# A change to a kernel

A Trainium2 kernel in raw Bass. Each change is traced through the code before it is run; then its result is given, and at the end why.

## The inputs

From the reference program:

~~~python
D_MODEL = 1024
BATCH = 1
SEQ = 128
DEPTH = 1
DEC_BATCH = 1
DEC_SEQ = 512
PAST_LEN = 256
GRID_W = 64
ATT_WIDTH = D_MODEL // 2
CONV_WIDTH = D_MODEL - ATT_WIDTH
HEAD_DIM = 64
N_ATT_HEADS = ATT_WIDTH // HEAD_DIM
CONV_K = 3
WIN_ROWS_MAX = 8
WIN_COLS = 16
COL_BLOCK = 16
KEY_SPAN = COL_BLOCK + WIN_COLS
N_COL_BLOCKS = GRID_W // COL_BLOCK
CTX_Q_BLOCK = 128
N_GROUPS = 4
EXPERTS_PER_GROUP = 4
N_EXPERTS = N_GROUPS * EXPERTS_PER_GROUP
TOP_K = 2
D_EXPERT = D_MODEL // 4
ALPHA = (2 * DEPTH) ** 0.25
BETA = (8 * DEPTH) ** -0.25
LN_EPS = 1e-5
NEG_INF = -1e30
kernel_name = "hybrid_natten_shortconv_hmoe_diffusion_step"
_drawn_inputs = setup_inputs
def setup_inputs(seed: int = 0) -> dict:
    key = jax.random.key(seed)
    ks = jax.random.split(key, 22)
    D = D_MODEL
    mix = ATT_WIDTH + CONV_WIDTH
    def nrm(k, shape, s):
        return s * jax.random.normal(k, shape, jnp.float32)
    return {
        "x_prompt": nrm(ks[0], (BATCH, SEQ, D), 1.0),
        "x_sample": nrm(ks[1], (DEC_BATCH, DEC_SEQ, D), 1.0),
        "cache_k": nrm(ks[2], (DEC_BATCH, DEPTH, N_ATT_HEADS, PAST_LEN, HEAD_DIM), 1.0),
        "cache_v": nrm(ks[3], (DEC_BATCH, DEPTH, N_ATT_HEADS, PAST_LEN, HEAD_DIM), 1.0),
        "c": nrm(ks[4], (DEC_BATCH, D), 1.0),
        "c_ctx": nrm(ks[5], (D,), 1.0),
        "w_ada": nrm(ks[6], (DEPTH, D, 6 * D), 0.5 * D ** -0.5),
        "b_ada": nrm(ks[7], (DEPTH, 6 * D), 0.02),
        "w_in": nrm(ks[8], (DEPTH, D, 3 * ATT_WIDTH + 3 * CONV_WIDTH), D ** -0.5),
        "conv_w": nrm(ks[9], (DEPTH, CONV_K, CONV_WIDTH), CONV_K ** -0.5),
        "rpb": nrm(ks[10], (DEPTH, N_ATT_HEADS, 2 * WIN_ROWS_MAX - 1, 2 * WIN_COLS - 1), 0.1),
        "w_out": nrm(ks[11], (DEPTH, mix, D), BETA * mix ** -0.5),
        "ln1_g": 1.0 + nrm(ks[12], (DEPTH, D), 0.02),
        "ln1_b": nrm(ks[13], (DEPTH, D), 0.02),
        "w_router_group": nrm(ks[14], (DEPTH, D, N_GROUPS), D ** -0.5),
        "b_router_group": nrm(ks[15], (DEPTH, N_GROUPS), 0.01),
        "w_router_expert": nrm(ks[16], (DEPTH, D, N_EXPERTS), D ** -0.5),
        "b_router_expert": nrm(ks[17], (DEPTH, N_EXPERTS), 0.01),
        "w_expert_in": nrm(ks[18], (DEPTH, N_EXPERTS, D, 2 * D_EXPERT), D ** -0.5),
        "w_expert_out": nrm(ks[19], (DEPTH, N_EXPERTS, D_EXPERT, D), BETA * D_EXPERT ** -0.5),
        "ln2_g": 1.0 + nrm(ks[20], (DEPTH, D), 0.02),
        "ln2_b": nrm(ks[21], (DEPTH, D), 0.02),
    }
def setup_inputs(seed=0):
    import zlib
    import numpy as np
    out = dict(_drawn_inputs(seed))
    spreads = {}
    factors = {'cache_k': 8.0,
     'cache_v': 6.845,
     'rpb': 64.0,
     'ln1_g': 2.789,
     'b_router_group': 159.06,
     'b_router_expert': 45.259,
     'ln2_g': 25.804,
     'ln2_b': 23.994,
     'ln1_b': 3.844}
    for name, (base, spread) in spreads.items():
        noise = np.random.default_rng([zlib.crc32(name.encode()), seed]).standard_normal(out[name].shape)
        drawn = base * np.exp(spread * noise) if base else spread * noise
        out[name] = __import__('jax').numpy.asarray(drawn.astype(out[name].dtype))
    for name, factor in factors.items():
        out[name] = (out[name] * factor).astype(out[name].dtype)
    return out
~~~

## The kernel

This version passes the check below. Parts that the changes do not touch are left out, as marked.

~~~python
import concourse.bass as bass
from concourse import mybir
from contextlib import ExitStack
def build(nc, ins, outs):
    fp32 = mybir.dt.float32
    fp32r = mybir.dt.float32r
    i32 = mybir.dt.int32
    ALU = mybir.AluOpType
    ACT = mybir.ActivationFunctionType
    AX = mybir.AxisListType
    NS = ins["x_sample"].shape[1]
    NP = ins["x_prompt"].shape[1]
    D = ins["x_sample"].shape[2]
    TOK = NS + NP
    P = 128
    KD = D // P
    NT = TOK // P
    TS = NS // P
    HEADS, PAST, DH = ins["cache_k"].shape[2:]
    AW = HEADS * DH
    HP = HEADS // 2
    GRID = 64
    ROWS = NS // GRID
    NB, CB, SPAN = 4, 16, 32
# ... lines 25 to 27 left out
    NE = ins["w_expert_in"].shape[1]
    NG = 4
    EG = NE // NG
    DE = ins["w_expert_out"].shape[2]
    CH = 512
# ... lines 33 to 35 left out
    CAP = P
    MORE = (2 * TOK) // CAP
    SLOTS = (NE + MORE) * CAP
    NA = 2 * 6
    RP0 = CB
# ... lines 41 to 52 stand in the diff
    C_CH = C_BACK + P
    C_COL = C_CH + NE + MORE + 1
    C_END = C_COL + P
    ctx = ExitStack()
    with ctx:
        def sb(name, shape, dt=fp32):
            return ctx.enter_context(nc.sbuf_tensor(name, shape, dt))
        def sem(name):
            return ctx.enter_context(nc.semaphore(name))
# ... lines 62 to 67 left out
        uni = sb("uni", [P, 11264])
        cond_r = sb("cond_r", [P, KD, 4], fp32r)
        const = sb("const", [P, C_END])
# ... lines 71 to 84 stand in the diff
        back = const[:, C_BACK:C_BACK + P]
        tri = const[:, C_TRI:C_TRI + P]
        mask3 = const[:, C_MASK:C_MASK + 3 * SPAN].rearrange("p (a k) -> p a k", a=3)
        def dram(name, shape, dt=fp32):
            return nc.dram_tensor(name, shape, dt, kind="Internal").ap()
        def dap(t, offset, pattern):
            return bass.AP(tensor=t.tensor, offset=offset, ap=pattern)
# ... lines 92 to 95 left out
        h2_dram = dram("h2_rows", (TOK, D))
# ... lines 97 to 123 left out
        ln1_g = uni[:, 3 * D:4 * D]
        ln1_b = uni[:, 4 * D:5 * D]
        h2_rows = uni[:, 5200:5200 + 2 * D].rearrange("p (b d) -> p b d", b=2)
# ... lines 127 to 141 stand in the diff
        aT_lo = act_lo[:, 2 * D:2 * D + 4 * P].rearrange("p (b k t) -> p b k t", b=2, k=2)
# ... lines 143 to 203 left out
        s_rpz = sem("rpb_pad_zeroed")
# ... lines 205 to 228 left out
        s_wrl = sem("router_weights_loaded")
# ... lines 230 to 240 left out
        s_h2c = sem("h2_T_ready")
# ... lines 242 to 253 stand in the diff
        s_hgt = sem("rows_transposed_for_expert")
# ... lines 255 to 271 left out
        s_ovg = sem("overflow_rows_gathered")
        s_ovs = sem("overflow_rows_stored")
        s_fv = sem("final_vectors_loaded")
        s_fy = [sem(f"final_rows_gathered_{n}") for n in range(NT)]
        s_fg = sem("first_rows_weighted")
# ... lines 277 to 306 left out
        T_ORDER = [NT - 1] + list(range(NT - 1))
# ... lines 308 to 310 left out
        def _(sp):
# ... lines 312 to 393 left out
            for n, t in enumerate(T_ORDER):
                sp.wait_ge(s_fin[n], 1)
                dst = outs["y_prompt"][0] if t == NT - 1 else outs["y_sample"][0][t * P:(t + 1) * P, :]
                sp.dma_start(dst, x1[:, t, :]).then_inc(s_done, 16)
# ... lines 398 to 400 left out
        def _(pool):
# ... lines 402 to 408 stand in the diff
            pool.dma_start(rp_dram, rp_pad[0:HEADS * DR, :]).then_inc(s_rp, 16)
            pool.wait_ge(s_rp, 32)
            for h in range(HEADS):
                for a in range(3):
                    src = dap(rp_dram, h * DR * RPW + RP0 - CB + 8 * a, [[1, CB], [RPW, DR], [1, SPAN]])
                    pool.dma_start(bias_t[CB * h:CB * h + CB, a, :, :], src).then_inc(s_bt, 16)
            pool.dma_start(ck_nat.rearrange("p a (h d) -> p a h d", h=HEADS)[:, 0],
                           ins["cache_k"][0, 0][:, 0:P, :].rearrange("h t d -> t h d")).then_inc(s_ck, 16)
# ... lines 417 to 425 stand in the diff
            pool.dma_start(bias_dram, bias_t.rearrange("p a r k -> p (a r k)")).then_inc(s_bd, 16)
            pool.wait_ge(s_bd, 16)
            def load_bias(h):
                if h >= 2:
                    pool.wait_ge(s_nm, NB * (h - 1))
                for a in range(3):
                    src = dap(bias_dram, h * CB * 3 * TW + a * TW,
# ... lines 433 to 445 left out
            for n, t in enumerate(T_ORDER):
                pool.wait_ge(s_xn, n + 1)
                nc.gpsimd.tensor_tensor(x1[:, t, :], x1[:, t, :], ln1_g, ALU.mult).then_inc(s_plc, 1)
                pool.wait_ge(s_h2, n + 1)
                pool.dma_start(h2_dram[t * P:(t + 1) * P, :], h2_rows[:, n % 2, :]).then_inc(s_h2s[n % 2], 16)
                pool.wait_ge(s_plc, n + 1)
                nc.gpsimd.tensor_tensor(x1[:, t, :], x1[:, t, :], ln1_b, ALU.add).then_inc(s_x1, 1)
            pool.wait_ge(s_lc, 1)
            pool.wait_ge(s_x1, NT)
# ... lines 455 to 462 stand in the diff
            for c in range(NE + 4):
                if c < NE:
                    if c >= 2:
                        pool.wait_ge(s_hgt, c - 1)
                    gather(c, c % 2, list_s[:, c:c + 1])
                if c >= 4:
# ... lines 469 to 481 stand in the diff
            for b in range(2):
                pool.wait_ge(s_yst[b], 16 * (NE // 2))
# ... lines 484 to 493 stand in the diff
                    pool.wait_ge(s_fv, 64)
                y1 = fin_y[:, n, 0, :]
                nc.gpsimd.tensor_tensor(y1, y1, fin_v[:, cond_of(T_ORDER[n]), :], ALU.mult).then_inc(s_fm, 1)
            def add_shift(n):
                pool.wait_ge(s_fw, n)
                xt = x1[:, T_ORDER[n], :]
                nc.gpsimd.tensor_tensor(xt, xt, fin_v[:, 3, :], ALU.add).then_inc(s_fin[n], 1)
# ... lines 501 to 511 left out
        def _(act):
# ... lines 513 to 663 left out
            def h2_copy(n):
                act.wait_ge(s_h2t, n + 1)
                if n >= 1:
                    act.wait_ge(s_lg, n)
                else:
                    act.wait_ge(s_mlo, HP + 1)
                nc.scalar.activation(h2_T[:, 0:4, :], PS[:, 4, :].rearrange("p (k t) -> p k t", k=4), ACT.Copy)
                nc.scalar.activation(h2_T[:, 4:8, :], PS[:, 5, :].rearrange("p (k t) -> p k t", k=4), ACT.Copy).then_inc(s_h2c, 1)
            def root(n):
                act.wait_ge(s_var, n + 1)
                nc.scalar.activation(std[:, n % 2:n % 2 + 1], mv[:, n % 2, 1:2], ACT.Sqrt, bias=eps).then_inc(s_std, 1)
            def normed(n):
                act.wait_ge(s_nb, n + 1)
                nc.scalar.activation(x1[:, T_ORDER[n], :], ln_t[:, n % 2, :], ACT.Identity, bias=nbias[:, n % 2:n % 2 + 1],
# ... lines 678 to 684 stand in the diff
            def expert_whi(e, h):
                b = e % 2
                if e < 2:
                    act.wait_ge(s_mo, NT)
                else:
                    act.wait_ge(s_hid, e - 1)
                act.wait_ge(s_raw[b][h], 16 * (NCH // 2 + e // 2 + 1))
                half = slice(h * 4 * CH, (h + 1) * 4 * CH)
                nc.scalar.activation(w_hi[:, b, half], raw[:, b, half], ACT.Copy).then_inc((s_whi, s_whp)[h], 1)
# ... lines 694 to 705 left out
            def half_tanh(c, b):
                act.wait_ge(s_hid, c + 1)
                nc.scalar.activation(sil[:, 0, :], PS[:, b, 0:DE], ACT.Tanh, scale=0.5).then_inc(s_ex, 1)
            def act_hi_copy(c, b):
                act.wait_ge(s_at, c + 1)
                nc.scalar.activation(aT_hi[:, b, :, :], PS[:, 4, 0:2 * P].rearrange("p (k t) -> p k t", k=2), ACT.Copy).then_inc(s_ahi, 1)
            def y_copy(c):
                b = c % 2
                act.wait_ge(s_y, c + 1)
# ... lines 715 to 727 stand in the diff
                    y_copy(c - 2)
# ... lines 729 to 742 left out
            with act.If(more > 0):
                act.wait_ge(s_yst[1], 16 * (NE // 2))
                with act.Fori(0, more) as i:
# ... lines 746 to 757 left out
                    nc.scalar.activation(wo_hi, raw_o[:, 1, :].rearrange("p (k n) -> p k n", k=2), ACT.Copy).then_inc(s_ohi, 1)
# ... lines 759 to 762 left out
                    nc.scalar.activation(y_sb[:, 1, :], PS[:, 6:8, :].rearrange("p a n -> p (a n)"), ACT.Copy).then_inc(s_ya, 1)
# ... lines 764 to 770 stand in the diff
            for n in range(NT):
# ... lines 772 to 780 left out
        def _(dve):
            chain = [0]
            def link(ins_):
                chain[0] += 1
                ins_.then_inc(s_dv, 1)
                dve.wait_ge(s_dv, chain[0])
# ... lines 787 to 931 left out
            def inverse(n):
                b = n % 2
                dve.wait_ge(s_std, n + 1)
                link(V.reciprocal(rstd[:, b:b + 1], std[:, b:b + 1]))
            def scaled(dst, src, n, g, b_):
# ... lines 937 to 944 stand in the diff
                    if n == 0:
                        dve.wait_ge(s_cache, 32)
                    link(V.tensor_scalar(lin_a[:, j, :], lin_a[:, j, :], 1.0, None, ALU.add))
# ... lines 948 to 957 left out
                V.tensor_tensor(row, PS[:, b:b + 2, :].rearrange("p a n -> p (a n)"), gate_a[:, j, :], ALU.mult).then_inc(s_mor, 1)
                dve.wait_ge(s_mor, n + 1)
                link(V.scalar_tensor_tensor(out=row, in0=x1[:, t, :], scalar=ALPHA, in1=row, op0=ALU.mult, op1=ALU.add))
                moments(row, n)
                inverse(n)
# ... lines 963 to 968 stand in the diff
                else:
                    dve.wait_ge(s_whp, e + 1)
# ... lines 971 to 1035 stand in the diff
            link(V.tensor_reduce(ov, above, AX.X, ALU.add))
            ends = rt[:, 1180:1180 + NE]
            steps = [ends, rt[:, 30:30 + NE]]
            src = ov
            for i in range(4):
                dst, w = steps[(i + 1) % 2], 1 << i
                V.tensor_copy(dst[:, 0:w], src[:, 0:w])
                link(V.tensor_tensor(dst[:, w:NE], src[:, w:NE], src[:, 0:NE - w], ALU.add))
                src = dst
# ... lines 1045 to 1074 stand in the diff
                                 const[:, C_IOTA:C_IOTA + MORE].unsqueeze(2).to_broadcast([P, MORE, NE]), ALU.is_le))
            link(V.tensor_reduce(over_f[:, 1:1 + MORE], le, AX.X, ALU.add))
# ... lines 1077 to 1084 stand in the diff
                                ALU.subtract).then_inc(s_olo, 1)
            def gathered_lo(c, b):
                dve.wait_ge(s_ghi, c + 1)
                V.tensor_tensor(hgT_lo[:, b, :, :], PS[:, 2:4, :].rearrange("p a (k t) -> p (a k) t", k=4),
                                hgT_hi[:, b, :, :].bitcast(fp32), ALU.subtract).then_inc(s_glo, 1)
            def silu_times_up(c, b):
# ... lines 1091 to 1096 left out
                V.scalar_tensor_tensor(out=sil[:, 2, :], in0=sil[:, 1, :], scalar=0.5, in1=PS[:, b, DE:2 * DE],
                                       op0=ALU.mult, op1=ALU.mult).then_inc(s_sl, 1)
            def act_lo_sub(c, b):
# ... lines 1100 to 1107 stand in the diff
                if c >= 1:
# ... lines 1109 to 1114 left out
                if c + 2 < NE:
# ... lines 1116 to 1121 stand in the diff
                    expert_wlo(i + NE, 1, 0)
                    expert_wlo(i + NE, 1, 1)
# ... lines 1124 to 1126 left out
                    act_lo_sub(i + NE, 1)
# ... lines 1128 to 1134 stand in the diff
                xt = x1[:, T_ORDER[n], :]
                link(V.scalar_tensor_tensor(out=xt, in0=xt, scalar=ALPHA, in1=fin_y[:, n, 0, :], op0=ALU.mult, op1=ALU.add))
# ... lines 1137 to 1158 left out
        def _(pe):
# ... lines 1160 to 1283 left out
            def values(u):
# ... lines 1285 to 1295 left out
                else:
# ... lines 1297 to 1299 left out
                    for j in range(4):
                        h = 2 * j + u - UNITS
                        mm = T.matmul(PS[r:r + DH, 6, j * P:(j + 1) * P], stage[:, 0, h * DH:(h + 1) * DH],
# ... lines 1303 to 1309 left out
            for u in range(NU + 3):
                if u < NU:
                    scores(u)
                if u == 1:
                    for m in range(HP):
                        mm = T.transpose(PS[:, 6, m * P:(m + 1) * P], kT[:, m, NS:TOK], ident)
# ... lines 1316 to 1322 left out
            def mix_out(n):
                t = T_ORDER[n]
                if n >= 2:
                    pe.wait_ge(s_mor, n - 1)
# ... lines 1327 to 1335 stand in the diff
            def turn_h2(n):
                pe.wait_ge(s_h2, n + 1)
                if n >= 1:
                    pe.wait_ge(s_h2c, n)
                for k in range(KD):
# ... lines 1341 to 1370 stand in the diff
                else:
                    pe.wait_ge(s_hg[b], 16 * (c // 2 + 1))
                if not isinstance(c, int) or c >= 1:
                    pe.wait_ge(s_glo, c)
                for k in range(KD):
                    mm = T.transpose(PS[:, 2 + k // 4, (k % 4) * P:(k % 4 + 1) * P], hg[:, b, k * P:(k + 1) * P], ident)
                mm.then_inc(s_hgt, 1)
            def up_half(c, b, h):
# ... lines 1379 to 1386 left out
                for k in range(4 * h, 4 * h + 4):
                    mm = three(PS[:, b, :], hgT_hi[:, b, k, :], hgT_lo[:, b, k, :], wh[:, k, :], wl[:, k, :], k == 0, k == KD - 1)
                if h == 1:
                    mm.then_inc(s_hid, 1)
            def down(c, b):
# ... lines 1392 to 1395 left out
                for h in range(2):
                    for k in range(2):
                        mm = three(PS[:, 6 + h, :], aT_hi[:, b, k, :], aT_lo[:, b, k, :], wo_hi[:, k, h * CH:(h + 1) * CH],
                                   wo_lo[:, k, h * CH:(h + 1) * CH], k == 0, k == 1)
                mm.then_inc(s_y, 1)
            def turn_act(c, b):
                pe.wait_ge(s_sl, 2 * c + 2)
                if not isinstance(c, int) or c >= 1:
                    pe.wait_ge(s_alo, c)
# ... lines 1405 to 1418 stand in the diff
                    turn_rows(c + 1, (c + 1) % 2)
# ... lines 1420 to 1432 left out
def constants():
    import numpy as np
    P, NE, CAP, NT, MORE, SPAN, CB, NS = 128, 16, 128, 5, 10, 32, 16, 8
    ident = np.eye(P, dtype=np.float32)
    tri = np.triu(np.ones((P, P), np.float32), 1)
# ... lines 1438 to 1440 left out
    for kind in range(3):
        key = k + (32, 8, 0)[kind]
        q = c + (48, 16, 0)[kind]
# ... lines 1444 to 1453 stand in the diff
_INS = ["x_prompt", "x_sample", "cache_k", "cache_v", "c", "c_ctx", "w_ada", "b_ada", "w_in", "conv_w", "rpb", "w_out",
        "ln1_g", "ln1_b", "w_router_group", "b_router_group", "w_router_expert", "b_router_expert", "w_expert_in",
# ... lines 1456 to 1458 left out
def kernel(**inputs):
# ... lines 1460 to 1464 left out
    arrays, ins, outs = {}, {}, {}
# ... lines 1466 to 1468 left out
    for name in _INS + ["const"]:
        a = arrays[f"in_{name}"]
        ins[name] = nc.dram_tensor(f"in_{name}", a.shape, _mybir.dt.from_np(a.dtype), kind="ExternalInput").ap()
    for name, shape in _OUTS:
        outs[name] = nc.dram_tensor(f"out_{name}", shape, _mybir.dt.float32, kind="ExternalOutput").ap()
# ... lines 1474 to 1476 left out
~~~

## The check

Each version is built for the chip and then run in the instruction-level simulator with its race detector on. The run must end, and the outputs must be finite and agree with the reference within bounds. A version can fail by a data race, a semaphore race, a deadlock, NaN or inf, wrong values, a read of memory that it has not written, or a refusal by the build. The simulator fills memory that was never written with NaN and refuses most reads of bytes that still belong to an earlier tile.

## Change 1, to the kernel above

~~~diff
--- before.py
+++ after.py
@@ -41,12 +41,15 @@
     RPW = 64
     DR = 2 * ROWS - 1
     TW = DR * SPAN
+    NR = 24
+    E_AT = 8
+    AWAY = 4096.0
     UNITS = 2 * HP * NB
     NU = UNITS + 2
     C_ID, C_TRI, C_MASK = 0, P, 2 * P
-    C_RANK = C_MASK + 3 * SPAN
-    C_E128 = C_RANK + NG
-    C_OVER = C_E128 + NE
+    C_GROUP = C_MASK + 3 * SPAN
+    C_NUM = C_GROUP + NE
+    C_OVER = C_NUM + NE
     C_TOK = C_OVER + NE
     C_IOTA = C_TOK + NT
     C_BACK = C_IOTA + MORE
@@ -71,14 +74,14 @@
         rows = sb("rows", [P, P])
         cols = sb("cols", [P, P])
         modc = sb("modc", [P, 6 * KD, 2])
-        wr = sb("wr", [P, KD, NG + NE])
-        logits = sb("logits", [P, NT, NG + NE])
+        wr = sb("wr", [P, KD, NR])
+        logits = sb("logits", [P, NT, NR])
         small = sb("small", [P, 96])
         gates = sb("gates", [P, 2, NT])
-        rb = sb("rb", [P, NG + NE])
+        rb = sb("rb", [P, NR])
         over_i = sb("over_i", [P, 1 + MORE], i32)
         over_col = sb("over_col", [P, 1], i32)
-        slot_i = sb("slot_i", [P, 2, NT], i32)
+        slot_i = sb("slot_i", [P, NT, 2], i32)
         PS = ctx.enter_context(nc.psum_tensor("PS", [P, 8, 512], fp32))
         ones = rows
         ident = const[:, C_ID:C_ID + P]
@@ -127,15 +130,29 @@
         ln_t = uni[:, 8 * D:10 * D].rearrange("p (b d) -> p b d", b=2)
         h2_T = uni[:, 10 * D:11 * D].rearrange("p (k t) -> p k t", k=KD)
         rt = uni[:, 9700:11264]
-        slot_hot = uni[:, 8192:8192 + 2 * NT * P].rearrange("p (i s) -> p i s", i=2 * NT)
-        chunk_ge = uni[:, 7248:7248 + 2 * NT * (NE + MORE + 1)].rearrange("p (i c) -> p i c", i=2 * NT)
-        chunk_tok = uni[:, 7520:7520 + 2 * NT * (NE + MORE)].rearrange("p (i c) -> p i c", i=2 * NT)
+        slot_hot = uni[:, 7248:7248 + 4 * P].rearrange("p (b c s) -> p b c s", b=2, c=2)
+        OH = uni[:, 7760:7760 + 2 * NT * NE].rearrange("p (t c e) -> p t c e", t=NT, c=2)
+        chunk_tok = uni[:, 7920:7920 + 4 * NE].rearrange("p (b c e) -> p b c e", b=2, c=2)
+        before = uni[:, 7984:7984 + 2 * NE].rearrange("p (b e) -> p b e", b=2)
+        both = uni[:, 8016:8016 + 2 * NE].rearrange("p (b e) -> p b e", b=2)
+        at_pos = uni[:, 8048:8048 + 2 * NE].rearrange("p (c e) -> p c e", c=2)
+        e_open = uni[:, 8080:8080 + NE]
+        g_top = uni[:, 8096:8096 + 8 * NT].rearrange("p (t j) -> p t j", t=NT)
+        e_top = uni[:, 8136:8136 + 8 * NT].rearrange("p (t j) -> p t j", t=NT)
+        g_at = uni[:, 8176:8184].bitcast(mybir.dt.uint32)
+        place = cols[:, 0:2 * NT].rearrange("p (t c) -> p t c", t=NT)
+        e_num = cols[:, 10:10 + 2 * NT].rearrange("p (t c) -> p t c", t=NT)
+        e_at = cols[:, 20:28].bitcast(mybir.dt.uint32)
+        g_num = cols[:, 28:29]
+        over_hot = uni[:, 8192:8192 + 2 * NT * P].rearrange("p (i s) -> p i s", i=2 * NT)
+        chunk_ge = uni[:, 7248:7248 + 2 * NT * (NE + MORE)].rearrange("p (i c) -> p i c", i=2 * NT)
+        over_tok = uni[:, 7520:7520 + 2 * NT * MORE].rearrange("p (i c) -> p i c", i=2 * NT)
         raw_o = uni[:, 0:2 * 2 * D].rearrange("p (b n) -> p b n", b=2)
         hg = uni[:, 4096:4096 + 2 * D].rearrange("p (b n) -> p b n", b=2)
         y_sb = uni[:, 6144:6144 + 2 * D].rearrange("p (b n) -> p b n", b=2)
         sil = uni[:, 8192:8192 + 3 * DE].rearrange("p (b n) -> p b n", b=3)
         list_s = uni[:, 9480:9480 + NE + MORE].bitcast(i32)
-        slot_f = uni[:, 9510:9510 + 2 * NT].rearrange("p (c t) -> p c t", c=2)
+        slot_f = uni[:, 9510:9510 + 2 * NT]
         hgT_hi = act_hi[:, 0:2 * D].rearrange("p (b k t) -> p b k t", b=2, k=KD)
         hgT_lo = act_lo[:, 0:2 * D].rearrange("p (b k t) -> p b k t", b=2, k=KD)
         aT_hi = act_hi[:, 2 * D:2 * D + 4 * P].rearrange("p (b k t) -> p b k t", b=2, k=2)
@@ -242,12 +259,16 @@
         s_rb = sem("router_biases_loaded")
         s_sl = sem("expert_silu_steps")
         s_lg = sem("logits_sum_ready")
-        s_one = sem("choices_ready")
-        s_pos = sem("positions_ready")
+        s_one = sem("choices_of_tile_ready")
+        s_plr = sem("places_of_tile_ready")
+        s_d12 = sem("gate_exponents_ready")
+        s_pos = sem("positions_of_tile_ready")
         s_slot = sem("slots_ready")
         s_gexp = sem("group_exp_ready")
-        s_hot = sem("list_one_hots_ready")
-        s_lt = sem("list_sums_ready")
+        s_hot = sem("overflow_one_hots_ready")
+        s_ls = sem("list_of_tile_added")
+        s_cnt = sem("counts_ready")
+        s_lt = sem("overflow_list_sums_ready")
         s_lc = sem("list_ready")
         s_rawo = [sem("raw_out_loaded_0"), sem("raw_out_loaded_1")]
         s_hg = [sem("rows_gathered_0"), sem("rows_gathered_1")]
@@ -402,7 +423,9 @@
             nc.gpsimd.memset(rows[:, :], 0.0).then_inc(s_rpz, 1)
             nc.gpsimd.memset(rp_pad, 0.0).then_inc(s_rpz, 1)
             nc.gpsimd.memset(eps, EPS).then_inc(s_rpz, 1)
-            pool.wait_ge(s_rpz, 3)
+            nc.gpsimd.memset(wr[:, :, NG:E_AT], 0.0).then_inc(s_rpz, 1)
+            nc.gpsimd.memset(rb[:, NG:E_AT], -3.0e38).then_inc(s_rpz, 1)
+            pool.wait_ge(s_rpz, 5)
             pool.dma_start(rp_pad[0:HEADS * DR, RP0:RP0 + 2 * CB - 1],
                            ins["rpb"][0].rearrange("h r c -> (h r) c")).then_inc(s_rp, 16)
             pool.wait_ge(s_rp, 16)
@@ -417,9 +440,9 @@
             pool.dma_start(ck_nat.rearrange("p a (h d) -> p a h d", h=HEADS)[:, 1],
                            ins["cache_k"][0, 0][:, P:2 * P, :].rearrange("h t d -> t h d")).then_inc(s_ck, 16)
             pool.dma_start(wr[:, :, 0:NG], ins["w_router_group"][0].rearrange("(k p) n -> p k n", p=P)).then_inc(s_wrl, 16)
-            pool.dma_start(wr[:, :, NG:NG + NE], ins["w_router_expert"][0].rearrange("(k p) n -> p k n", p=P)).then_inc(s_wrl, 16)
+            pool.dma_start(wr[:, :, E_AT:NR], ins["w_router_expert"][0].rearrange("(k p) n -> p k n", p=P)).then_inc(s_wrl, 16)
             pool.dma_start(rb[:, 0:NG], dap(ins["b_router_group"], 0, [[0, P], [1, NG]])).then_inc(s_rb, 16)
-            pool.dma_start(rb[:, NG:NG + NE], dap(ins["b_router_expert"], 0, [[0, P], [1, NE]])).then_inc(s_rb, 16)
+            pool.dma_start(rb[:, E_AT:NR], dap(ins["b_router_expert"], 0, [[0, P], [1, NE]])).then_inc(s_rb, 16)
             pool.wait_ge(s_rows, 1)
             nc.gpsimd.memset(ones[:, :], 1.0).then_inc(s_rpz, 1)
             pool.wait_ge(s_bm, 1)
@@ -455,8 +478,8 @@
             for b in range(2):
                 pool.wait_ge(s_h2s[b], 16 * (NT // 2 + 1 - b))
             def gather(c, b, col):
-                pool.indirect_dma_start(hg[:, b, :], None, h2_dram,
-                                        bass.IndirectOffsetOnAxis(ap=col, axis=0)).then_inc(s_hg[b], 16)
+                pool.indirect_dma_start(hg[:, b, :], None, h2_dram, bass.IndirectOffsetOnAxis(ap=col, axis=0),
+                                        bounds_check=TOK - 1, oob_is_err=False).then_inc(s_hg[b], 16)
             def store_rows(c):
                 pool.wait_ge(s_ya, c + 1)
                 pool.dma_start(y_dram[c * CAP:(c + 1) * CAP, :], y_sb[:, c % 2, :]).then_inc(s_yst[c % 2], 16)
@@ -469,13 +492,14 @@
                     store_rows(c - 4)
             more = overflow_chunks(pool)
             with pool.If(more > 0):
+                pool.wait_ge(s_lc, 2)
                 with pool.Fori(0, more) as i:
                     pool.wait_ge(s_hgt, i + NE)
                     nc.gpsimd.tensor_copy(over_col[:, :], list_s[:, bass.ds(i + NE, 1)]).then_inc(s_ovc, 1)
                     with pool.If(more > 0):
                         pool.wait_ge(s_ovc, i + 1)
-                    pool.indirect_dma_start(hg[:, 1, :], None, h2_dram,
-                                            bass.IndirectOffsetOnAxis(ap=over_col[:, 0:1], axis=0)).then_inc(s_ovg, 16)
+                    pool.indirect_dma_start(hg[:, 1, :], None, h2_dram, bass.IndirectOffsetOnAxis(ap=over_col[:, 0:1], axis=0),
+                                            bounds_check=TOK - 1, oob_is_err=False).then_inc(s_ovg, 16)
                     pool.wait_ge(s_ya, i + (NE + 1))
                     pool.dma_start(y_dram[bass.ds((i + NE) * CAP, CAP), :], y_sb[:, 1, :]).then_inc(s_ovs, 16)
                     pool.wait_ge(s_ovs, 16 * i + 16)
@@ -484,10 +508,9 @@
             pool.wait_ge(s_olo, NE)
             pool.wait_ge(s_slot, 1)
             def token_rows(n):
-                t = T_ORDER[n]
                 for c in range(2):
                     pool.indirect_dma_start(fin_y[:, n, c, :], None, y_dram,
-                                            bass.IndirectOffsetOnAxis(ap=slot_i[:, c, t:t + 1], axis=0)).then_inc(s_fy[n], 16)
+                                            bass.IndirectOffsetOnAxis(ap=slot_i[:, n, c:c + 1], axis=0)).then_inc(s_fy[n], 16)
             def gate_rows(n):
                 pool.wait_ge(s_fs, n + 1)
                 if n == 0:
@@ -678,7 +701,7 @@
                                      scale=rstd[:, n % 2:n % 2 + 1]).then_inc(s_xn, 1)
             root(0)
             normed(0)
-            for n in range(1, NT):
+            for n in range(1, NT - 1):
                 h2_copy(n - 1)
                 root(n)
                 normed(n)
@@ -715,13 +738,16 @@
                 if c >= 2:
                     act.wait_ge(s_yst[b], 16 * (c // 2))
                 nc.scalar.activation(y_sb[:, b, :], PS[:, 6:8, :].rearrange("p a n -> p (a n)"), ACT.Copy).then_inc(s_ya, 1)
+            h2_copy(NT - 2)
             expert_whi(0, 0)
+            root(NT - 1)
+            normed(NT - 1)
             expert_whi(0, 1)
             h2_copy(NT - 1)
-            act.wait_ge(s_one, 1)
+            expert_whi(1, 0)
+            act.wait_ge(s_d12, 1)
             nc.scalar.activation(rt[:, 0:NG * NT], rt[:, 0:NG * NT], ACT.Exp)
             nc.scalar.activation(rt[:, 900:900 + NT], rt[:, 900:900 + NT], ACT.Exp).then_inc(s_gexp, 1)
-            expert_whi(1, 0)
             gathered_hi(0, 0)
             for c in range(NE):
                 if c >= 2:
@@ -764,7 +790,7 @@
             def weight_rows(n):
                 act.wait_ge(s_fy[n], 32)
                 y1 = fin_y[:, n, 0, :]
-                nc.scalar.activation(y1, y1, ACT.Copy, scale=gates[:, 0, T_ORDER[n]:T_ORDER[n] + 1]).then_inc(s_fg, 1)
+                nc.scalar.activation(y1, y1, ACT.Copy, scale=gates[:, 0, n:n + 1]).then_inc(s_fg, 1)
             act.wait_ge(s_slot, 1)
             weight_rows(0)
             weight_rows(1)
@@ -937,8 +963,43 @@
                 b = n % 2
                 link(V.scalar_tensor_tensor(out=dst, in0=src, scalar=mv[:, b, 0:1], in1=g, op0=ALU.subtract, op1=ALU.mult))
                 return V.scalar_tensor_tensor(out=dst, in0=dst, scalar=rstd[:, b:b + 1], in1=b_, op0=ALU.mult, op1=ALU.add)
+            def choose(n):
+                lg = logits[:, n, :]
+                dve.wait_ge(s_lg, n + 1)
+                if n == 0:
+                    dve.wait_ge(s_rb, 32)
+                link(V.tensor_tensor(lg, PS[:, 6, 0:NR], rb[:, :], ALU.add))
+                link(V.max(g_top[:, n, :], lg[:, 0:E_AT]))
+                link(V.max_index(g_at, g_top[:, n, :], lg[:, 0:E_AT]))
+                link(V.tensor_copy(g_num, g_at[:, 0:1]))
+                link(V.tensor_scalar(e_open, const[:, C_GROUP:C_GROUP + NE], g_num, -3.0e38, ALU.not_equal, ALU.mult))
+                link(V.tensor_tensor(e_open, e_open, lg[:, E_AT:NR], ALU.add))
+                link(V.max(e_top[:, n, :], e_open))
+                link(V.max_index(e_at, e_top[:, n, :], e_open))
+                link(V.tensor_copy(e_num[:, n, :], e_at[:, 0:2]))
+                link(V.tensor_tensor(OH[:, n], const[:, C_NUM:C_NUM + NE].unsqueeze(1).to_broadcast([P, 2, NE]),
+                                     e_num[:, n, :].unsqueeze(2).to_broadcast([P, 2, NE]), ALU.is_equal))
+                if n == 0:
+                    link(V.memset(before[:, 0, :], 0.0))
+                link(V.tensor_tensor(both[:, n % 2, :], OH[:, n, 0, :], OH[:, n, 1, :], ALU.add))
+                V.tensor_tensor(before[:, (n + 1) % 2, :], before[:, n % 2, :], both[:, n % 2, :], ALU.add).then_inc(s_one, 1)
+                if n >= 2:
+                    dve.wait_ge(s_ls, n - 1)
+                V.tensor_scalar(chunk_tok[:, n % 2], OH[:, n], const[:, C_TOK + n:C_TOK + n + 1], None, ALU.mult)
+            def put(n):
+                dve.wait_ge(s_pos, n + 1)
+                src = PS[:, 6, 32:32 + NE] if n < 3 else PS[:, n - 1, 0:NE]
+                link(V.tensor_tensor(at_pos, OH[:, n], src.unsqueeze(1).to_broadcast([P, 2, NE]), ALU.mult))
+                link(V.tensor_reduce(place[:, n, :], at_pos, AX.X, ALU.add))
+                if n >= 2:
+                    dve.wait_ge(s_ls, n - 1)
+                V.tensor_tensor(slot_hot[:, n % 2], const[:, C_COL:C_COL + P].unsqueeze(1).to_broadcast([P, 2, P]),
+                                place[:, n, :].unsqueeze(2).to_broadcast([P, 2, P]), ALU.is_equal).then_inc(s_plr, 1)
+            link(V.memset(uni[:, 5120:5200], 0.0))
             for n, t in enumerate(T_ORDER):
                 j = cond_of(t)
+                if n >= 2:
+                    put(n - 2)
                 if n <= 1:
                     dve.wait_ge(s_vec[j], 80 if j == 1 else 48)
                     dve.wait_ge(s_xr[j], 16)
@@ -963,6 +1024,8 @@
                 V.tensor_scalar(nbias[:, n % 2:n % 2 + 1], mv[:, n % 2, 0:1], rstd[:, n % 2:n % 2 + 1], -1.0, ALU.mult,
                                 ALU.mult).then_inc(s_nb, 1)
                 scaled(h2_rows[:, n % 2, :], row, n, lin_a[:, j, :], lin_b[j]).then_inc(s_h2, 1)
+                if n >= 1:
+                    choose(n - 1)
             def expert_wlo(e, b, h):
                 if h == 0:
                     dve.wait_ge(s_whi, e + E0 + 1)
@@ -971,65 +1034,23 @@
                 half = slice(h * 4 * CH, (h + 1) * 4 * CH)
                 V.tensor_tensor(w_lo[:, b, half], raw[:, b, half], w_hi[:, b, half].bitcast(fp32),
                                 ALU.subtract).then_inc((s_wlo, s_wlp)[h], 1)
-            L = logits[:, :, :]
-            dve.wait_ge(s_lg, NT)
+            expert_wlo(0, 0, 0)
+            put(NT - 2)
+            choose(NT - 1)
+            put(NT - 1)
+            dve.wait_ge(s_ls, NT)
+            V.tensor_scalar(list_s[:, 0:NE], PS[:, 7, 0:NE], AWAY, None, ALU.add).then_inc(s_lc, 1)
+            expert_wlo(0, 0, 1)
             dve.wait_ge(s_xn, NT)
-            dve.wait_ge(s_rb, 32)
-            link(V.tensor_tensor(L, PS[:, 6, 0:NT * (NG + NE)].rearrange("p (t n) -> p t n", t=NT),
-                                 rb[:, :].unsqueeze(1).to_broadcast([P, NT, NG + NE]), ALU.add))
-            def tile(at, *dims):
-                n = 1
-                for d in dims:
-                    n *= d
-                v = rt[:, at:at + NT * n]
-                if len(dims) == 1:
-                    return v.rearrange("p (t a) -> p t a", t=NT)
-                return v.rearrange("p (t a b) -> p t a b", t=NT, a=dims[0])
-            gexp, gmax, oh_g = tile(0, NG), tile(100, 1), tile(120, NG)
-            tmp16, e4, oh1, oh2 = tile(200, NG, EG), tile(300, EG), tile(340, EG), tile(380, EG)
-            m1, m2, e4b, tmp4 = tile(420, 1), tile(440, 1), tile(460, EG), tile(500, NG)
-            d12 = rt[:, 900:900 + NT].rearrange("p (t a) -> p t a", t=NT)
-            OH1, OH2, OHS = tile(540, NG, EG), tile(640, NG, EG), tile(740, NG, EG)
-            V.memset(rt[:, 740 + NT * NE:740 + (NT + 1) * NE], 0.0)
-            rank = const[:, C_RANK:C_RANK + NG].unsqueeze(1).to_broadcast([P, NT, NG])
-            def first_of(src, top, dst):
-                link(V.tensor_tensor(dst, src, top.to_broadcast([P, NT, NG]), ALU.is_equal))
-                link(V.tensor_tensor(dst, dst, rank, ALU.mult))
-                link(V.tensor_reduce(tmp4[:, :, 0:1], dst, AX.X, ALU.max))
-                link(V.tensor_tensor(dst, rank, tmp4[:, :, 0:1].to_broadcast([P, NT, NG]), ALU.is_equal))
-            link(V.tensor_reduce(gmax, L[:, :, 0:NG], AX.X, ALU.max))
-            first_of(L[:, :, 0:NG], gmax, oh_g)
-            link(V.tensor_tensor(gexp, L[:, :, 0:NG], gmax.to_broadcast([P, NT, NG]), ALU.subtract))
-            link(V.tensor_tensor(tmp16, L[:, :, NG:NG + NE].rearrange("p t (a b) -> p t a b", a=NG),
-                                 oh_g.unsqueeze(3).to_broadcast([P, NT, NG, EG]), ALU.mult))
-            link(V.tensor_reduce(e4, tmp16.rearrange("p t a b -> p t b a"), AX.X, ALU.add))
-            link(V.tensor_reduce(m1, e4, AX.X, ALU.max))
-            first_of(e4, m1, oh1)
-            link(V.scalar_tensor_tensor(out=e4b, in0=oh1, scalar=-3.0e38, in1=e4, op0=ALU.mult, op1=ALU.add))
-            link(V.tensor_reduce(m2, e4b, AX.X, ALU.max))
-            first_of(e4b, m2, oh2)
-            V.tensor_tensor(d12, m2, m1, ALU.subtract).then_inc(s_one, 1)
-            for src, dst in ((oh1, OH1), (oh2, OH2)):
-                for t in range(NT):
-                    a = V.tensor_tensor(dst[:, t], oh_g[:, t, :].unsqueeze(2).to_broadcast([P, NG, EG]),
-                                        src[:, t, :].unsqueeze(1).to_broadcast([P, NG, EG]), ALU.mult)
-            link(a)
-            V.tensor_tensor(OHS, OH1, OH2, ALU.add).then_inc(s_one, 1)
-            dve.wait_ge(s_gexp, 1)
-            gw = rt[:, 920:920 + 3 * NT].rearrange("p (a t) -> p a t", a=3)
-            d12f = rt[:, 900:900 + NT]
-            link(V.tensor_reduce(gw[:, 0, :], gexp, AX.X, ALU.add))
-            link(V.scalar_tensor_tensor(out=gw[:, 1, :], in0=d12f, scalar=1.0, in1=gw[:, 0, :], op0=ALU.add, op1=ALU.mult))
-            link(V.reciprocal(gates[:, 0, :], gw[:, 1, :]))
-            link(V.tensor_tensor(gates[:, 1, :], gates[:, 0, :], d12f, ALU.mult))
-            pos = rt[:, 1000:1000 + NT * NE].rearrange("p (t e) -> p t e", t=NT)
+            gexp = rt[:, 0:NG * NT].rearrange("p (t a) -> p t a", t=NT)
+            d12 = rt[:, 900:900 + NT]
+            link(V.tensor_tensor(gexp, logits[:, :, 0:NG], g_top[:, :, 0:1].to_broadcast([P, NT, NG]), ALU.subtract))
+            V.tensor_tensor(d12, e_top[:, :, 1], e_top[:, :, 0], ALU.subtract).then_inc(s_d12, 1)
             cnt = rt[:, 1100:1100 + NE]
             ov = rt[:, 1120:1120 + NE]
             base = rt[:, 1140:1140 + NE]
-            big = rt[:, 1200:1200 + NT * NE].rearrange("p (t e) -> p t e", t=NT)
-            dve.wait_ge(s_pos, 1)
-            link(V.tensor_copy(pos, PS[:, 7, 0:NT * NE].rearrange("p (t e) -> p t e", t=NT)))
-            link(V.tensor_copy(cnt, PS[:, 7, NT * NE:(NT + 1) * NE]))
+            dve.wait_ge(s_cnt, 1)
+            link(V.tensor_copy(cnt, PS[:, 6, 64:64 + NE]))
             above = rt[:, 1320:1320 + NE * (NT - 1)].rearrange("p (e j) -> p e j", e=NE)
             link(V.tensor_tensor(above, cnt.unsqueeze(2).to_broadcast([P, NE, NT - 1]),
                                  const[:, C_CH + 1:C_CH + NT].unsqueeze(1).to_broadcast([P, NE, NT - 1]), ALU.is_gt))
@@ -1045,30 +1066,36 @@
             link(V.tensor_tensor(base, ends, ov, ALU.subtract))
             link(V.tensor_scalar(base, base, float(CAP), None, ALU.mult))
             link(V.tensor_tensor(base, base, const[:, C_OVER:C_OVER + NE], ALU.add))
-            link(V.tensor_scalar(big, pos, float(CAP), None, ALU.is_ge))
-            link(V.tensor_tensor(big, big, base.unsqueeze(1).to_broadcast([P, NT, NE]), ALU.mult))
-            link(V.tensor_tensor(pos, pos, big, ALU.add))
-            link(V.tensor_tensor(pos, pos, const[:, C_E128:C_E128 + NE].unsqueeze(1).to_broadcast([P, NT, NE]), ALU.add))
-            for c, oh in ((0, OH1), (1, OH2)):
-                link(V.tensor_tensor(big, pos, oh.rearrange("p t a b -> p t (a b)"), ALU.mult))
-                link(V.tensor_reduce(slot_f[:, c, :], big, AX.X, ALU.add))
+            own = rt[:, 1200:1200 + 2 * NT]
+            far = rt[:, 1220:1220 + 2 * NT]
+            pick = rt[:, 400:400 + 2 * NT * NE].rearrange("p (i e) -> p i e", i=2 * NT)
+            at = place.rearrange("p t c -> p (t c)")
+            link(V.tensor_tensor(pick, OH.rearrange("p t c e -> p (t c) e"), base.unsqueeze(1).to_broadcast([P, 2 * NT, NE]), ALU.mult))
+            link(V.tensor_reduce(own, pick, AX.X, ALU.add))
+            link(V.tensor_scalar(far, at, float(CAP), None, ALU.is_ge))
+            link(V.tensor_tensor(far, far, own, ALU.mult))
+            link(V.tensor_tensor(far, far, at, ALU.add))
+            link(V.scalar_tensor_tensor(out=slot_f, in0=e_num.rearrange("p t c -> p (t c)"), scalar=float(CAP), in1=far,
+                                        op0=ALU.mult, op1=ALU.add))
+            V.tensor_copy(slot_i.rearrange("p t c -> p (t c)"), slot_f).then_inc(s_slot, 1)
+            dve.wait_ge(s_gexp, 1)
+            gw = rt[:, 920:920 + 3 * NT].rearrange("p (a t) -> p a t", a=3)
+            link(V.tensor_reduce(gw[:, 0, :], gexp, AX.X, ALU.add))
+            link(V.scalar_tensor_tensor(out=gw[:, 1, :], in0=d12, scalar=1.0, in1=gw[:, 0, :], op0=ALU.add, op1=ALU.mult))
+            link(V.reciprocal(gates[:, 0, :], gw[:, 1, :]))
+            link(V.tensor_tensor(gates[:, 1, :], gates[:, 0, :], d12, ALU.mult))
             slots = rt[:, 50:50 + 2 * NT]
-            place = rt[:, 70:70 + 2 * NT]
-            slot_v = slot_f.rearrange("p c t -> p (c t)")
-            NC1 = NE + MORE + 1
-            link(V.tensor_tensor(chunk_ge, slot_v.unsqueeze(2).to_broadcast([P, 2 * NT, NC1]),
-                                 const[:, C_CH:C_CH + NC1].unsqueeze(1).to_broadcast([P, 2 * NT, NC1]), ALU.is_ge))
+            over_at = rt[:, 70:70 + 2 * NT]
+            NC1 = NE + MORE
+            link(V.tensor_tensor(chunk_ge, slot_f.unsqueeze(2).to_broadcast([P, 2 * NT, NC1]),
+                                 const[:, C_CH + 1:C_CH + 1 + NC1].unsqueeze(1).to_broadcast([P, 2 * NT, NC1]), ALU.is_ge))
             link(V.tensor_reduce(slots, chunk_ge, AX.X, ALU.add))
-            link(V.scalar_tensor_tensor(out=place, in0=slots, scalar=-float(CAP), in1=slot_v, op0=ALU.mult, op1=ALU.add))
-            link(V.tensor_tensor(chunk_tok, chunk_ge[:, :, 0:NC1 - 1], chunk_ge[:, :, 1:NC1], ALU.subtract))
-            for c in range(2):
-                a = V.tensor_tensor(chunk_tok[:, c * NT:(c + 1) * NT, :], chunk_tok[:, c * NT:(c + 1) * NT, :],
-                                    const[:, C_TOK:C_TOK + NT].unsqueeze(2).to_broadcast([P, NT, NC1 - 1]), ALU.mult)
-            for c in range(2):
-                V.tensor_tensor(slot_hot[:, c * NT:(c + 1) * NT, :],
-                                const[:, C_COL:C_COL + P].unsqueeze(1).to_broadcast([P, NT, P]),
-                                place[:, c * NT:(c + 1) * NT].unsqueeze(2).to_broadcast([P, NT, P]), ALU.is_equal).then_inc(s_hot, 1)
-            V.tensor_copy(slot_i[:, :, :], slot_f).then_inc(s_slot, 1)
+            link(V.scalar_tensor_tensor(out=over_at, in0=slots, scalar=-float(CAP), in1=slot_f, op0=ALU.mult, op1=ALU.add))
+            link(V.tensor_tensor(over_tok, chunk_ge[:, :, NE - 1:NC1 - 1], chunk_ge[:, :, NE:NC1], ALU.subtract))
+            link(V.tensor_tensor(over_tok.rearrange("p (t c) m -> p t c m", c=2), over_tok.rearrange("p (t c) m -> p t c m", c=2),
+                                 const[:, C_TOK:C_TOK + NT].unsqueeze(2).unsqueeze(3).to_broadcast([P, NT, 2, MORE]), ALU.mult))
+            V.tensor_tensor(over_hot, const[:, C_COL:C_COL + P].unsqueeze(1).to_broadcast([P, 2 * NT, P]),
+                            over_at.unsqueeze(2).to_broadcast([P, 2 * NT, P]), ALU.is_equal).then_inc(s_hot, 1)
             over_f = rt[:, 1300:1301 + MORE]
             le = rt[:, 1320:1320 + MORE * NE].rearrange("p (i e) -> p i e", i=MORE)
             link(V.tensor_tensor(le, ends.unsqueeze(1).to_broadcast([P, MORE, NE]),
@@ -1077,8 +1104,6 @@
             link(V.tensor_scalar(over_f[:, 1:1 + MORE], over_f[:, 1:1 + MORE], float(NE - 1), None, ALU.min))
             link(V.tensor_copy(over_f[:, 0:1], ends[:, NE - 1:NE]))
             V.tensor_copy(over_i[:, :], over_f).then_inc(s_over, 1)
-            dve.wait_ge(s_lt, 1)
-            V.tensor_copy(list_s, PS[:, 5, 0:NE + MORE]).then_inc(s_lc, 1)
             def expert_olo(e, b):
                 dve.wait_ge(s_ohi, e + 1)
                 V.tensor_tensor(wo_lo, raw_o[:, b, :].rearrange("p (k n) -> p k n", k=2), wo_hi.bitcast(fp32),
@@ -1100,8 +1125,6 @@
                 dve.wait_ge(s_ahi, c + 1)
                 V.tensor_tensor(aT_lo[:, b, :, :], PS[:, 4, 0:2 * P].rearrange("p (k t) -> p k t", k=2),
                                 aT_hi[:, b, :, :].bitcast(fp32), ALU.subtract).then_inc(s_alo, 1)
-            expert_wlo(0, 0, 0)
-            expert_wlo(0, 0, 1)
             gathered_lo(0, 0)
             expert_wlo(1, 1, 0)
             for c in range(NE):
@@ -1116,6 +1139,8 @@
                     expert_wlo(c + 2, c % 2, 0)
             expert_olo(NE - 1, (NE - 1) % 2)
             act_lo_sub(NE - 1, (NE - 1) % 2)
+            dve.wait_ge(s_lt, 1)
+            V.tensor_scalar(list_s[:, NE:NE + MORE], PS[:, 5, 0:MORE], AWAY, None, ALU.add).then_inc(s_lc, 1)
             more = overflow_chunks(dve)
             with dve.If(more > 0):
                 with dve.Fori(0, more) as i:
@@ -1128,7 +1153,7 @@
             def add_rows(n):
                 dve.wait_ge(s_fg, n + 1)
                 y1, y2 = fin_y[:, n, 0, :], fin_y[:, n, 1, :]
-                V.scalar_tensor_tensor(out=y1, in0=y2, scalar=gates[:, 1, T_ORDER[n]:T_ORDER[n] + 1], in1=y1,
+                V.scalar_tensor_tensor(out=y1, in0=y2, scalar=gates[:, 1, n:n + 1], in1=y1,
                                        op0=ALU.mult, op1=ALU.add).then_inc(s_fs, 1)
             def residual(n):
                 dve.wait_ge(s_fm, n + 1)
@@ -1327,9 +1352,11 @@
                 ts = slice(t * P, (t + 1) * P)
                 for c in range(2):
                     wh, wl = w_slot(w_hi, OUT_N[c]), w_slot(w_lo, OUT_N[c])
+                    if c == 1 and n >= 2:
+                        router(n - 2)
+                    if c == 1 and n >= 3:
+                        fill(n - 3)
                     for k in range(KD):
-                        if n >= 1 and c == 1 and k == KD // 2:
-                            turn_h2(n - 1)
                         mm = three(PS[:, 2 * (n % 2) + c, :], h_hi[:, k, ts], h_lo[:, k, ts], wh[:, k, :], wl[:, k, :],
                                    k == 0, k == KD - 1)
                 mm.then_inc(s_mo, 1)
@@ -1341,30 +1368,47 @@
                     mm = T.transpose(PS[:, 4 + k // 4, (k % 4) * P:(k % 4 + 1) * P], h2_rows[:, n % 2, k * P:(k + 1) * P], ident)
                 mm.then_inc(s_h2t, 1)
             def router(n):
-                t = T_ORDER[n]
                 pe.wait_ge(s_h2c, n + 1)
+                if n >= 1:
+                    pe.wait_ge(s_one, n)
+                if 1 <= n <= 3:
+                    pe.wait_ge(s_plr, n)
                 for k in range(KD):
-                    mm = T.matmul(PS[:, 6, t * (NG + NE):(t + 1) * (NG + NE)], h2_T[:, k, :], wr[:, k, :],
-                                  start=(k == 0), stop=(k == KD - 1))
+                    mm = T.matmul(PS[:, 6, 0:NR], h2_T[:, k, :], wr[:, k, :], start=(k == 0), stop=(k == KD - 1))
                 mm.then_inc(s_lg, 1)
+            def rank(n):
+                pe.wait_ge(s_one, n + 1)
+                out = PS[:, 6, 32:32 + NE] if n < 3 else PS[:, n - 1, 0:NE]
+                T.matmul(out, tri, both[:, n % 2, :], start=True, stop=False)
+                T.matmul(out, ones[:, :], before[:, n % 2, :], start=False, stop=True).then_inc(s_pos, 1)
+            def fill(n):
+                pe.wait_ge(s_plr, n + 1)
+                for c in range(2):
+                    mm = T.matmul(PS[:, 7, 0:NE], slot_hot[:, n % 2, c, :], chunk_tok[:, n % 2, c, :],
+                                  start=(n == 0 and c == 0), stop=(n == NT - 1 and c == 1))
+                mm.then_inc(s_ls, 1)
             pe.wait_ge(s_mlo, HP + 1)
             pe.wait_ge(s_clo, 4)
             pe.wait_ge(s_wlo, E0)
             pe.wait_ge(s_wrl, 32)
+            pe.wait_ge(s_rpz, 6)
             mix_out(0)
-            for n in range(1, NT):
+            mix_out(1)
+            turn_h2(0)
+            for n in range(2, NT):
                 mix_out(n)
-                router(n - 1)
+                turn_h2(n - 1)
+                rank(n - 2)
+            router(NT - 2)
+            fill(NT - 3)
             turn_h2(NT - 1)
+            rank(NT - 2)
             router(NT - 1)
-            oh = rt[:, 740:740 + (NT + 1) * NE].rearrange("p (t e) -> p t e", t=NT + 1)
-            pe.wait_ge(s_one, 2)
-            pe.wait_ge(s_rpz, 4)
-            T.matmul(PS[:, 7, 0:(NT + 1) * NE], tri, oh, start=True, stop=False)
-            for s in range(NT):
-                mm = T.matmul(PS[:, 7, (s + 1) * NE:(NT + 1) * NE], ones[:, :],
-                              oh[:, s, :].unsqueeze(1).to_broadcast([P, NT - s, NE]), start=False, stop=(s == NT - 1))
-            mm.then_inc(s_pos, 1)
+            fill(NT - 2)
+            rank(NT - 1)
+            fill(NT - 1)
+            pe.wait_ge(s_one, NT)
+            T.matmul(PS[:, 6, 64:64 + NE], ones[:, :], before[:, NT % 2, :], start=True, stop=True).then_inc(s_cnt, 1)
             def turn_rows(c, b, over=False):
                 if over:
                     pe.wait_ge(s_ovg, 16 * (c - NE) + 16)
@@ -1405,14 +1449,16 @@
                 for k in range(2):
                     mm = T.transpose(PS[:, 4, k * P:(k + 1) * P], sil[:, 2, k * P:(k + 1) * P], ident)
                 mm.then_inc(s_at, 1)
-            for i in range(2 * NT):
-                if i % NT == 0:
-                    pe.wait_ge(s_hot, i // NT + 1)
-                mm = T.matmul(PS[:, 5, 0:NE + MORE], slot_hot[:, i, :], chunk_tok[:, i, :], start=(i == 0), stop=(i == 2 * NT - 1))
-            mm.then_inc(s_lt, 1)
+            def overflow_list():
+                pe.wait_ge(s_hot, 1)
+                for i in range(2 * NT):
+                    mm = T.matmul(PS[:, 5, 0:MORE], over_hot[:, i, :], over_tok[:, i, :], start=(i == 0), stop=(i == 2 * NT - 1))
+                mm.then_inc(s_lt, 1)
             turn_rows(0, 0)
             for c in range(NE):
                 up_half(c, c % 2, 0)
+                if c == 0:
+                    overflow_list()
                 if c >= 1:
                     turn_act(c - 1, (c - 1) % 2)
                 if c + 1 < NE:
@@ -1444,10 +1490,10 @@
         lo = np.clip(q - 8, 0, 48)
         masks.append(np.where((key >= lo) & (key < lo + 16), 0.0, -1e30).astype(np.float32))
     row = np.concatenate([
-        np.arange(4, 0, -1), np.arange(NE) * CAP, NE * CAP - CAP - np.arange(NE) * CAP]).astype(np.float32)
-    tok = np.arange(NT)[None, :] * P + np.arange(P)[:, None]
+        np.arange(NE) // 4, np.arange(NE), NE * CAP - CAP - np.arange(NE) * CAP]).astype(np.float32)
+    tok = np.array([NT - 1] + list(range(NT - 1)))[None, :] * P + np.arange(P)[:, None] - 4096
     iota = np.arange(MORE)
-    chunks = np.concatenate([np.arange(NE + MORE + 1) * CAP, np.arange(CAP) - CAP])
+    chunks = np.concatenate([np.arange(NE + MORE + 1) * CAP, np.arange(CAP)])
     return np.concatenate([ident, tri, *masks, np.tile(row, (P, 1)), tok.astype(np.float32),
                            np.tile(iota, (P, 1)).astype(np.float32), ident[::-1],
                            np.tile(chunks, (P, 1)).astype(np.float32)], axis=1).astype(np.float32)
~~~

### Trace

1. Hunks in order.
   - Constants: NR=24, E_AT=8, AWAY=4096; C_RANK/C_E128 become C_GROUP/C_NUM.
   - Buffers: wr, logits and rb widen to 24 columns; slot_i becomes [P,NT,2]; new views in uni 7248..8184 and in cols 0..28.
   - Semaphores: s_plr, s_d12, s_ls, s_cnt.
   - Pool: two more memsets on s_rpz, wait 5; gathers take a bounds check; `wait_ge(s_lc, 2)` enters the overflow branch.
   - ACT: last h2_copy/root/normed and the exponents move; gates are indexed by n.
   - DVE: choose/put per tile, memset of uni 5120:5200, new slot arithmetic, list in two parts.
   - PE: router/rank/fill per tile in banks 6, 2, 3, 7; counts in bank 6; overflow list in bank 5.
   - constants(): new group and number rows, tokens in T_ORDER minus 4096, C_COL from 0.

2. Router padding. Pool writes wr[:, :, 4:8]=0 and rb[:, 4:8]=-3e38, then waits s_rpz 5 before the DMAs into 0:4 and 8:24. All 24 columns are written. PE waits s_wrl 32 and s_rpz 6 (5 plus ones). DVE waits s_rb 32, whose DMAs are issued after the wait for 5. V.max sees 8 group values and 16 expert values, all finite.

3. Can the tile pipeline deadlock? PE runs mix 0, mix 1, turn 0; then mix 2 with router 0 before c=1, turn 1, rank 0. ACT's h2_copy(0) needs turn 0, which needs s_h2 1 from DVE n=0. DVE n=1 needs root(1), after h2_copy(0). choose(0) waits s_lg 1 from router 0, inside mix 2, whose own wait is s_mor 1. rank 0 waits s_one 1; put(0), in DVE n=2, waits s_pos 1. No cycle.

4. Middle trip, n=3. mix 3 holds router 1 (s_h2c 2, s_one 1, s_plr 1) and fill 0 (s_plr 1). put(0) was issued before DVE's n=2 work, so s_plr 1 arrives. Turn 2 needs s_h2 3, from DVE n=2 before choose(1). rank 1 needs choose(1), which needs router 1, earlier on PE. put(1) then runs. choose(2) waits s_ls 1, supplied by fill 0. It closes.

5. Tail. After mix 4 (router 2, fill 1), turn 3 and rank 2 come router 3, fill 2, turn 4, rank 3, router 4, fill 3, rank 4, fill 4, counts. ACT does h2_copy(3), whi(0,0) (s_mo 5), root 4, normed 4, whi(0,1), h2_copy(4). DVE n=4 puts 2, and its inverse needs s_std 5; choose(3) needs router 3, which needs s_plr 3 from put(2). DVE then runs wlo(0,0,0), put(3), choose(4), put(4), with s_ls 3 from fill 2 enough. The expert weight load's waits on SP are left out; the printed part has no cycle.

6. Bank 6: can PE write while DVE reads? choose(n) reads 0:24 and put(n<3) reads 32:48. Router n waits s_one n and, for n=1..3, s_plr n. rank n waits s_one n+1. Router 4 meets only choose(3), covered by s_one 4. The count matmul waits s_one 5. Each `start` clears bank bits only after earlier groups there have finished in PE order; the PSUM page of the Trainium skill gives that bank-wide clearing.

7. Banks 2, 3, 7, 5. rank 3 uses bank 2: s_one 4 follows DVE's reads of mix 1 and mix 3. rank 4 uses bank 3. turn_rows(0) overwrites both only after a gather, after s_lc, after put(4). Bank 7 holds the sole open list group, started at n=0,c=0; other starts hit other banks. DVE reads it after s_ls 5, and down(0) comes later. Bank 5 is free after h2_copy(4), and turn_act uses bank 4 only.

8. Double buffers. choose(m) writes both[m%2] and before[(m+1)%2]. rank(m-1) reads before[(m-1)%2], the same slot; put(m-1) precedes choose(m) on DVE and waited s_pos m. For m=4: put(3), then choose(4). slot_hot and chunk_tok are reused after s_ls n-1. chunk_tok itself has no increment, but fill waits s_plr from later DVE work; the PSUM page of the Trainium skill calls the DVE queue strict FIFO, and links on later instructions intervene. Closed.

9. Overlays. uni 7248..8184 lies between h2_rows (ends 7248) and ln_t (8192). list_s at 9480 lies in ln_t[1], last read by normed(3), which precedes h2_copy(3), s_lg 4 and the list. rt work follows s_xn 5; its upper part overlaps h2_T, last read by router 4 before s_lg 5. over_hot 8192..9472 overlaps sil, but half_tanh(0) waits s_hid 1, issued after overflow_list. chunk_ge and over_tok overlap y_sb[1], written after s_y 2. Older uses of cols are left out.

10. Empty list slots: do they leave NaN? Filled entries are tok-4096+4096; empty ones are 4096 > 639 and skipped. hg[0]=4096..5120 holds ln1_b. hg[1]=5120..6144 is the 80-column gap plus h2_rows; the gap is what `V.memset(uni[:, 5120:5200], 0.0)` fills. Stale rows are finite and their y rows are never picked. Most of the memset's earlier readers are in omitted lines; DVE's printed point is after the attention work.

11. Arithmetic. tri counts k<m, and ones times before adds earlier tiles. C_GROUP = e//4; `not_equal` times -3e38 shuts other groups. Slot = 128e+pos+(pos>=128)*base. Thresholds 128..3328 are 26 entries; columns 15:25 minus 16:26 give chunks 16..25, ten as MORE asks. over_at spans 0..127, matching C_COL. The constant row is 48 wide, as C_GROUP..C_TOK. Tile order is T_ORDER in C_TOK, slot_i and gates alike.

12. s_slot now fires before gates are written. weight_rows(0) waits s_slot and s_fy[0] 32; that gather follows Pool's `wait_ge(s_olo, NE)`, whose increments come after gates on DVE. Ordered. The exponents wait s_d12 and DVE waits s_gexp after slot_i; whi(1,0) between depends on s_mo and raw loads.

13. s_lc 2: DVE adds it after s_lt 1, outside any branch, before its overflow loop. PE raises s_lt from s_hot at c=0. Pool needs it only to read columns 16 and up. No cycle.

14. The riskiest new access is the skipped-row read of hg[1], closed by the memset and by h2_rows; next is bank 6 sharing, closed by s_one and s_plr. No fault is found; the residue is omitted uses of cols and of uni 5120:5200. The forecast is a pass.

Verdict before the run: it passes the check (chance of passing: 77 in 100).

### Result

The version passed the check. It also gave the right result on a Trainium2 chip.

## Why change 1 passed

A near version produced NaN or inf:

~~~text
NonfiniteError: PS has 204 nan elements, 0.1556396484375%
~~~

From that version to this one:

~~~diff
--- before.py
+++ after.py
@@ -996,4 +996,5 @@
                 V.tensor_tensor(slot_hot[:, n % 2], const[:, C_COL:C_COL + P].unsqueeze(1).to_broadcast([P, 2, P]),
                                 place[:, n, :].unsqueeze(2).to_broadcast([P, 2, P]), ALU.is_equal).then_inc(s_plr, 1)
+            link(V.memset(uni[:, 5120:5200], 0.0))
             for n, t in enumerate(T_ORDER):
                 j = cond_of(t)
~~~

The weakest place is the skipped gather row. Empty list slots sum to 0, and `AWAY` now makes them 4096, above `bounds_check=TOK - 1` = 639, and with `oob_is_err=False` nothing is written to that row of `hg`. The next transpose reads whatever lay there. `hg[:, 1, :]` is uni 5120:6144; `h2_rows` begins at 5200, so columns 5120:5200 have no printed owner before the first odd expert's rows. `V.memset(uni[:, 5120:5200], 0.0)` is the line that gives them finite bytes. Skipped rows then carry finite leftovers into PE, and no slot points at their results.

The near version differs by that line alone and ended with "PS has 204 nan elements". The percentage gives 131072 elements, 128 × 1024, the size of `PS[:, 2:4, :]`, where `turn_rows` puts `hg`; the reader was likely `gathered_hi` or `gathered_lo`, which the message does not name. 204 is no multiple of 80, so likely some gap columns had earlier writes in omitted lines. The rule comes from the check: memory never written holds NaN.

On ordering, bank 6 is shared by router, rank and counts; `pe.wait_ge(s_one, n)` and `pe.wait_ge(s_plr, n)` hold PE behind the DVE reads.

The trace in hindsight. Step 10 decided it: it asked what a skipped row leaves in `hg[1]`, found the 80 columns 5120:5200 and named the memset, the very line the near version lacks. Steps 5, 9, 10 and 14 leaned partly on left-out lines: SP's weight loads, earlier uses of `cols`, and earlier readers of the gap. The pass settles those for the run's schedule and race check, and the chip gave the right result as well. Whether the overflow branch of step 13 was entered is not shown.

To carry over. When a gather starts to skip out-of-range rows, check every column of each destination buffer for a write before its first read, gaps between the overlaid views included, and confirm that results from skipped rows are never picked.
